# A change to a kernel

A Trainium2 kernel in raw Bass. Each change is traced through the code before it is run; then its result is given, and at the end why.

## The inputs

From the reference program:

~~~python
D_MODEL = 1024
BATCH = 1
SEQ = 256
DEPTH = 1
CHUNK = 64
RET_HEADS = 4
RET_DK = 128
RET_DV = 256
RET_QK_WIDTH = RET_HEADS * RET_DK
RET_V_WIDTH = RET_HEADS * RET_DV
LRU_WIDTH = 1024
LRU_BLOCKS = 4
LRU_BLOCK = LRU_WIDTH // LRU_BLOCKS
LRU_CONV = 4
LRU_C = 8.0
LRU_MIN_RAD = 0.9
LRU_MAX_RAD = 0.999
D_FF = 3 * D_MODEL
FFN_CONV = 3
ROPE_BASE = 10000.0
RMS_EPS = 1e-6
GN_EPS = 1e-6
IN_SIZES = (RET_QK_WIDTH, RET_QK_WIDTH, RET_V_WIDTH, RET_V_WIDTH,
            LRU_WIDTH, LRU_WIDTH, D_MODEL, D_MODEL)
D_IN = sum(IN_SIZES)
SPLIT_POINTS = tuple(sum(IN_SIZES[:i + 1]) for i in range(len(IN_SIZES) - 1))
DEPTH_2 = 2
D_MIX = D_MODEL
GLA_HEADS = 4
GLA_DV = 64
GLA_DK = GLA_DV // 2
GLA_GATE_RANK = 16
GLA_TAU = 16.0
GLA_CHUNK = 64
CONV_CH = D_MIX // 4
CONV_WIDTH = 31
SWA_Q_HEADS = 8
SWA_KV_HEADS = 2
SWA_HEAD_DIM = 64
SWA_WINDOW = 128
SWA_BLOCK = 128
D_FF_2 = 2816
LN_EPS = 1e-5
_drawn_inputs = setup_inputs
def setup_inputs(seed=0):
    out = dict(first_inputs(seed))
    for name, value in second_inputs(seed + 1).items():
        if name != "x":
            out[name + "_2"] = value
    return out
def setup_inputs(seed=0):
    import zlib
    import numpy as np
    out = dict(_drawn_inputs(seed))
    spreads = {}
    factors = {'merge_gate_b': 8.0,
     'ret_gn_w': 4.042,
     'lru_b_r': 52.164,
     'lru_b_i': 29.375,
     'ffn_conv_b': 2.881,
     'conv_ln_b_2': 3.617,
     'lru_conv_b': 3.187,
     'norm2_w': 2.786}
    for name, (base, spread) in spreads.items():
        noise = np.random.default_rng([zlib.crc32(name.encode()), seed]).standard_normal(out[name].shape)
        drawn = base * np.exp(spread * noise) if base else spread * noise
        out[name] = __import__('jax').numpy.asarray(drawn.astype(out[name].dtype))
    for name, factor in factors.items():
        out[name] = (out[name] * factor).astype(out[name].dtype)
    return out
~~~

## The kernel

This version passes the check below. Parts that the changes do not touch are left out, as marked.

~~~python
from contextlib import ExitStack
import numpy as np
import concourse.bass as bass
from concourse import mybir
F32 = mybir.dt.float32
F32R = mybir.dt.float32r
I32 = mybir.dt.int32
U8 = mybir.dt.uint8
ACT = mybir.ActivationFunctionType
ALU = mybir.AluOpType
AX = mybir.AxisListType.X
P = 128
T = 256
TT = T // P
D = 1024
KT = D // P
# ... lines 17 to 22 left out
LAYERS = 2
SWH, SWD = 8, 64
GH, GDK, GDV = 4, 32, 64
TAPS = 31
# ... lines 27 to 46 left out
TOTAL_UNITS = U1_END + LAYERS * UL
QUERY_UNITS = [U1_END + UL * l + UL_MIX + 5 + n for l in range(LAYERS) for n in range(2)]
# ... lines 49 to 61 left out
(ST_GLA, ST_CVAR, ST_L) = range(3)
DOWN_KG = ((0, 1, 2, 3, 4, 5), (5, 0, 1, 2, 3, 4))
WIDE_ORDER = ((0, 0), (1, 0), (0, 1), (1, 1))
MIX_ROWS = (0, 2, 3, 1)
HELD = 3
GATE_UNITS = [U1_END + UL * l + UL_MIX for l in range(LAYERS)]
def tail_passes(units):
    both, last = units[:-HELD], units[-HELD:]
    return [(c, t) for c in both for t in range(TT)] + [(c, t) for t in range(TT) for c in last]
def head_passes(units):
    first, both = units[:HELD], units[HELD:]
    return [(c, t) for t in range(TT) for c in first] + [(c, t) for c in both for t in range(TT)]
def pass_counts():
# ... lines 75 to 78 left out
    for l in range(LAYERS):
# ... lines 80 to 84 left out
    done = {key: n + 1 for n, key in enumerate(order)}
    return done, {c: max(done.get((c, t), 0) for t in range(TT)) for c in range(TOTAL_UNITS)}
DONE, USED = pass_counts()
(N_UP1, N_F, N_L) = (0, 1, 2)
NORMS = N_L + 3 * LAYERS
# ... lines 90 to 98 left out
def tables():
    t = {}
    a = np.arange(P)
    t["ident"] = np.eye(P)
    t["means"] = np.stack([np.full(P, 1 / D), np.full(P, 1 / 256)], axis=1)
    t["headsel"] = np.stack([a < 64, a >= 64], axis=1) / 64.0
    t["invf"] = np.power(np.float32(10000.0), -(a % 64).astype(np.float32) / np.float32(64))[:, None]
    t["sgn"] = np.where(a < 64, -1.0, 1.0)[:, None]
    lev = np.zeros((9, P, P))
    mask = np.zeros((LEV, P, P))
    half = (a[:, None] // 64 * 64 + np.arange(64)[None, :])
# ... lines 110 to 112 left out
        after = (a[:, None] > mid[None, :]) & (a[:, None] <= a[None, :])
        before = (a[:, None] > a[None, :]) & (a[:, None] <= mid[None, :])
# ... lines 115 to 118 left out
    mask[LEV - 1] = np.eye(P)
    t["lev"] = (lev / 16.0).transpose(1, 0, 2).reshape(P, -1)
    d = a[:, None] - np.arange(T)[None, :] + P
    alibi = np.where((d >= 0) & (d < P), -d, -1e30)
    t["alibi"] = np.concatenate([alibi, alibi[:, P:]], axis=1)
    i = np.arange(T)
    log_gamma = np.log1p(-np.power(2.0, -5.0 - np.arange(HEADS)))
    seen = (i[:, None] // CH) <= (i[None, :] // CH)
    dec = np.exp(log_gamma[:, None, None] * np.abs(i[:, None] - i[None, :])) * seen * DK ** -0.5
    t["ret"] = np.concatenate([dec[:, :P, :], dec[:, P:, P:]], axis=2).transpose(1, 0, 2).reshape(P, -1)
    names, at, parts = {}, 0, []
    for k, v in t.items():
        names[k] = (at, at + v.shape[1])
        at += v.shape[1]
        parts.append(v.astype(np.float32))
    near = np.take_along_axis(mask[1:], np.broadcast_to(half, (LEV - 1, P, 64)), axis=2)
    return names, np.concatenate(parts, axis=1), near.transpose(1, 0, 2).reshape(P, -1).astype(np.float32)
# ... lines 136 to 138 left out
def after(eng, s, n, e=0):
    if not isinstance(e, int):
        eng.wait_ge(s, e + n)
    elif n + e > 0:
        eng.wait_ge(s, n + e)
def build(nc, io, out):
    with ExitStack() as ctx:
        def sb(name, shape, dt=F32, scope=ctx):
            return scope.enter_context(nc.sbuf_tensor(name, shape, dt))
        def sem(name):
            return ctx.enter_context(nc.semaphore(name))
        x_t = sb("x_t", [P, TT, D])
        hn = sb("hn", [P, KT, T])
# ... lines 152 to 154 left out
        b_hi, b_lo = sb("b_hi", [P, KT, T], F32R, scope=bs), sb("b_lo", [P, KT, T], F32R, scope=bs)
        bs.close()
        diag = sb("diag", [P, 32, P])
# ... lines 158 to 214 left out
        up = sb("up", [P, 2, T + TAPS - 1], scope=m2)
# ... lines 216 to 228 left out
        stream = [ctx.enter_context(nc.psum_tensor(f"stream{n}", [P, 512], F32)) for n in range(3)]
        psm = ctx.enter_context(nc.psum_tensor("psm", [P, 4, 512], F32))
        ps7 = ctx.enter_context(nc.psum_tensor("ps7", [P, 512], F32))
# ... lines 232 to 246 left out
        op_ready, op_hi_ready, op_split = sem("op_ready"), sem("op_hi_ready"), sem("op_split")
# ... lines 248 to 256 left out
        half_done, pv_full, pt_full, pt_free = (sem(n) for n in ("half_done", "pv_full", "pt_full", "pt_free"))
# ... lines 258 to 261 left out
        up_ready, diag_loaded, dve_tap, pe_taps, gla_full, gla_free, ss_ready, ss_exp, p_ready = (sem(n) for n in (
            "up_ready", "diag_loaded", "dve_tap", "pe_taps", "gla_full", "gla_free", "ss_ready", "ss_exp", "p_ready"))
# ... lines 264 to 274 left out
        def xt_bank(t, h):
            return psm[:, h, :] if t else (stream[1][:, :], ps7[:, :])[h]
        def up_bank(g, t):
            return (stream[0], stream[1], stream[2], ps7)[2 * (g % 2) + t]
# ... lines 279 to 286 left out
        def _(sp):
            def fill(c, halves):
                s = c % NS
                if c >= NS:
                    sp.wait_ge(w_split, c - NS + 1)
                for dst, src in halves(raw[s]):
                    sp.dma_start(dst, src).then_inc(raw_loaded[s], 16)
            def load_gain(row, i):
                if i > N_F:
                    sp.wait_ge(x_ready, x_count(i - 1, 1, 1))
                sp.dma_start(gain[:, :], row.broadcast_to([P, D])).then_inc(gain_loaded, 16)
# ... lines 298 to 305 left out
            def interleaved(first, second):
                return lambda r: [(r[:, :, SWD * (2 * j + g):SWD * (2 * j + g) + SWD], src[:, :, SWD * j:SWD * j + SWD])
                                  for j in range(2) for g, src in enumerate((first, second))]
            sp.dma_start(x_t[:, :, :], io["x"][0].rearrange("(t p) d -> p t d", p=P)).then_inc(x_loaded, 16)
            w_in = rows(io["w_in"][0])
# ... lines 311 to 316 left out
            for name in ("lru_w_r", "lru_w_i"):
                fill(c, plain(io[name][0].rearrange("b (k p) n -> p (b k) n", p=P)))
# ... lines 319 to 322 left out
            for name in ("w_ret_o", "w_lru_o"):
                for i in range(4):
                    fill(c, plain(rows(io[name][0])[:, :, UC * i:UC * i + UC]))
                    c += 1
            for n, m in WIDE_ORDER:
                fill(c, wide_plain(rows(io["w_out"][0])[:, 4 * m:4 * m + 4, 512 * n:512 * n + 512]))
                c += 1
            w_up = rows(io["ffn_w_up"][0])
            for j in range(NF1):
                fill(U1_UP + j, pair(w_up[:, :, j * P:j * P + P], w_up[:, :, j * P + DFF1:j * P + DFF1 + P]))
                if j == 3:
                    load_gain(io["norm_f_w"].rearrange("(o d) -> o d", o=1), N_F)
# ... lines 335 to 341 left out
            down(U1_DOWN, io["ffn_w_down"][0], NF1)
            def ffn(c, l, f, i):
                g_rows, u_rows = rows(io["ffn_w_gate_2"][l, f]), rows(io["ffn_w_up_2"][l, f])
                for j in range(NF2):
                    g, k = UC * (j // 2), 4 * (j % 2)
                    fill(c + j, wide_up(g_rows[:, k:k + 4, g:g + UC], u_rows[:, k:k + 4, g:g + UC]))
                    if j == 8:
                        load_gain(io["norm_g_2"][l, 4 * f + 1:4 * f + 2, :], i)
                    if f == 0 and j in (12, 14, 16, 18):
                        n = 4 * (j - 12)
                        sp.wait_ge(unit_used, USED[c - UL + UL_WOUT + 3 if l else U1_UP - 1])
                        sp.dma_start(diag[:, n:min(n + 8, TAPS), :], io["conv_diag"][:, l, n:min(n + 8, TAPS), :]).then_inc(diag_loaded, 16)
                down(c + NF2, io["ffn_w_down_2"][l, f], NF2)
            for l in range(LAYERS):
                c0 = U1_END + UL * l
                ffn(c0, l, 0, N_L + 3 * l)
                c = c0 + UL_MIX
                wi = rows(io["w_in_2"][l])
                fill(c, lambda r: [(r[:, 0:4, 0:16], wi[:, 0:4, 768:784]), (r[:, 4:8, 0:16], wi[:, 4:8, 768:784])])
                for n, col in enumerate((0, 784, 1040, 1808)):
# ... lines 362 to 365 left out
                for n, col in enumerate((256, 512)):
                    fill(c + 7 + n, plain(wi[:, :, col:col + UC]))
                for u, m in enumerate(MIX_ROWS):
                    src = rows(io["w_out_2"][l])
                    fill(c + 9 + u, lambda r, src=src, m=m: [(deep(r)[:, n:n + 1, :], src[:, 2 * m + n:2 * m + n + 1, :])
                                                             for n in range(2)])
                sp.wait_ge(psm_full, PSM_1 + PSM_L * l + PSM_CROSS + 1)
                load_gain(io["norm_g_2"][l, 3:4, :], N_L + 3 * l + 1)
                ffn(c0 + UL_UP_B, l, 1, N_L + 3 * l + 2)
            for t in range(TT):
                for h in range(2):
                    sp.wait_ge(x_ready, x_count(NORMS - 1, t, h))
                    sp.dma_start(out[0, t * P:t * P + P, 512 * h:512 * h + 512], halve(x_t, t, h)).then_inc(out_stored, 16)
            sp.wait_ge(out_stored, 4 * 16)
        @block.gpsimd
        def _(pool):
# ... lines 382 to 406 left out
            for l in range(LAYERS):
# ... lines 408 to 411 left out
                nc.gpsimd.memset(up[:, :, 0:TAPS - 1], 0.0).then_inc(zeroed, 1)
# ... lines 413 to 424 left out
                tile_roots(True, l < LAYERS - 1)
        @block.scalar
        def _(act):
# ... lines 428 to 439 left out
            def hi(c):
                if c >= TOTAL_UNITS:
                    return
                s = c % NS
                act.wait_ge(raw_loaded[s], loads(c))
                if c >= NS:
                    act.wait_ge(unit_used, USED[c - NS])
                n = 16 if c in GATE_UNITS else UC
                nc.scalar.activation(w_hi[s][:, :, 0:n], raw[s][:, :, 0:n], ACT.Copy).then_inc(w_hi_ready, 1)
            def norm_hi():
                for k in range(KT):
                    count["normed"] += 1
                    act.wait_ge(normed, count["normed"])
                    nc.scalar.activation(a_hi[:, k, :], hn[:, k, :], ACT.Copy).then_inc(a_hi_ready, 1)
# ... lines 454 to 479 left out
            def operand_hi(dst, src, ready, used=0):
                act.wait_ge(*ready)
                if used:
                    act.wait_ge(unit_used, USED[used - 1])
                nc.scalar.activation(dst, src, ACT.Copy).then_inc(op_hi_ready, 1)
            def op(n):
                return op_ready, n
            act.dma_start(keep[:, 0:NFIRST], io["table"][:, 0:NFIRST]).then_inc(ident_loaded, 16)
            act.dma_start(sq[:, 0:2, :].rearrange("p a b -> p (a b)"), io["vec_rows"]).then_inc(vecs_loaded, 16)
            act.dma_start(pos_i, io["positions"].broadcast_to([P, T])).then_inc(small_loaded, 16)
            act.dma_start(sink_row[:, :], io["sink_row"]).then_inc(small_loaded, 16)
            act.dma_start(w2aug[:, :, :].rearrange("p l n -> p (l n)"), io["gate2"]).then_inc(small_loaded, 16)
# ... lines 492 to 495 left out
            act.dma_start(masks_f32, io["masks"]).then_inc(late_loaded, 16)
            act.dma_start(keep[:, NFIRST:NKEEP], io["table"][:, NFIRST:NKEEP]).then_inc(late_loaded, 16)
# ... lines 498 to 508 left out
            act.dma_start(hn[:, 0:6, :].rearrange("p k n -> p (k n)"),
                          io["table"][:, COLS["ret"][0]:COLS["ret"][1]]).then_inc(late_loaded, 16)
# ... lines 511 to 615 left out
            for d in range(6):
                hi(U1_DOWN + d + 3)
            x_half_square(5, 0, 0)
            x_half_square(6, 1, 0)
            for d in range(6, 9):
                hi(U1_DOWN + d + 3)
            x_half_square(7, 0, 1)
            hi(U1_END)
            turned_hi(N_F, 0, 2, 0)
            hi(U1_END + 1)
            x_half_square(8, 1, 1)
            x_square(N_F, 0, 1 / 16)
            hi(U1_END + 2)
            turned_hi(N_F, 1, 2, 0)
            x_square(N_F, 1, 1 / 16)
            def ffn(c0, f):
# ... lines 632 to 634 left out
                for j in range(NF2):
# ... lines 636 to 642 left out
                    hi(c0 + j + 3)
                    if j % 2 == 0 and g:
                        pair_hi(g - 1)
                for d in range(6):
                    hi(c0 + NF2 + d + 3)
# ... lines 648 to 651 left out
                for d in range(6, 9):
                    hi(c0 + NF2 + d + 3)
            def norm_of(f):
                return 1 + 3 * (f // 2) + 2 * (f % 2)
            def between(i, last, scale, group=None, col=None, next_scale=None):
                y_square(last, 0, 1, scale)
                hi(last + 1)
                if group is not None:
                    turned_hi(i, 0, group, col)
                hi(last + 2)
                y_square(last, 1, 1, scale)
                if group is not None:
                    x_square(i, 0, next_scale)
                hi(last + 3)
                if group is not None:
                    turned_hi(i, 1, group, col)
                    x_square(i, 1, next_scale)
            for l in range(LAYERS):
# ... lines 670 to 673 left out
                between(N_L + 3 * l, cm - 1, 1 / 16, 2 + l, 16, 1 / 32)
# ... lines 675 to 683 left out
                def turned_probabilities(b, banks):
                    act.wait_ge(pt_full, 2 * l + b + 1)
                    for m, at in enumerate((8 * b, 8 * b + 4, 2 * SWH + 4 * b)):
                        ins = nc.scalar.activation(pt[:, at:at + 4, :], banks[m].rearrange("p (n i) -> p n i", n=4), ACT.Copy)
                    ins.then_inc(pt_free, 1)
                hi(cm + 3)
                act.wait_ge(ps7_full, ps70 + PS7_Z + 1)
                link(nc.scalar.activation(lg[:, 0, :], ps7[:, 0:T], ACT.Abs))
                link(nc.scalar.activation(lg[:, 0, :], lg[:, 0, :], ACT.Exp, scale=-1.0))
                nc.scalar.activation(lg[:, 0, :], lg[:, 0, :], ACT.Ln, bias=one[:, 0:1]).then_inc(ez_ready, 1)
                hi(cm + 4)
# ... lines 695 to 700 left out
                hi(cm + 5)
                act.wait_ge(group_evac, gm + 4)
                nc.scalar.activation(th2[:, :, :], th2[:, :, :], ACT.Tanh, scale=0.5).then_inc(glu_th, 1)
                hi(cm + 6)
                hi(cm + 7)
                act.wait_ge(ps7_full, ps70 + PS7_V + 1)
                nc.scalar.activation(vs[:, :, :], ps7[:, 0:T].rearrange("p (t n) -> p t n", t=TT), ACT.Copy).then_inc(ps7_free, 1)
                act.wait_ge(psm_full, psm0 + PSM_CROSS + 1)
                nc.scalar.activation(s_cross[:, :, :], psm[:, :, 0:P], ACT.Copy).then_inc(psm_free, 1)
                hi(cm + 8)
# ... lines 711 to 713 left out
                for t in range(TT):
                    ins = nc.scalar.activation(vg[:, t, :], stream[(gm + 7) % 3][:, t * T:t * T + T], ACT.Identity,
                                               scale=rs4[:, 2 + t:3 + t])
                ins.then_inc(group_evac, 1)
                hi(cm + 9)
                exponentials(1)
# ... lines 720 to 742 stand in the diff
                y_square(last, 0, 1, 1 / 32)
                hi(last + 1)
                turned_hi(i, 0, 2 + l, 32)
                hi(last + 2)
                y_square(last, 1, 0, 1 / 32, (half_done, TT * l + 2))
                y_square(last, 1, 1, 1 / 32)
                x_square(i, 0, 1 / 16)
                hi(last + 3)
# ... lines 751 to 753 left out
                if l < LAYERS - 1:
                    between(N_L + 3 * l + 2, c0 + UL - 1, 1 / 16, 3 + l, 0, 1 / 16)
                else:
                    between(N_L + 3 * l + 2, c0 + UL - 1, 1 / 16)
        @block.vector
        def _(dve):
# ... lines 760 to 768 left out
            def lo(c):
                if c >= TOTAL_UNITS:
                    return
                s = c % NS
                dve.wait_ge(w_hi_ready, c + 1)
                n = 16 if c in GATE_UNITS else UC
                V.tensor_tensor(w_lo[s][:, :, 0:n], raw[s][:, :, 0:n], w_hi[s][:, :, 0:n].bitcast(F32),
                                ALU.subtract).then_inc(w_split, 1)
            def operand_lo(dst, src, hi_part):
                count["op_lo"] += 1
                dve.wait_ge(op_hi_ready, count["op_lo"])
                V.tensor_tensor(dst, src, hi_part.bitcast(F32), ALU.subtract).then_inc(op_split, 1)
            def inv_rms(p7):
                dve.wait_ge(ps7_full, p7 + 1)
                V.tensor_copy(rb[:, :], ps7[:, T:2 * T]).then_inc(ps7_free, 1)
                dve.wait_ge(ps7_free, p7 + 1)
            def normalise(group, col):
                def lo_tile(k):
                    dve.wait_ge(a_hi_ready, k + 1)
                    V.tensor_tensor(a_lo[:, k, :], hn[:, k, :], a_hi[:, k, :].bitcast(F32),
                                    ALU.subtract).then_inc(a_split, 1)
                for k in range(KT):
                    V.scalar_tensor_tensor(out=hn[:, k, :], in0=psm[:, k // 2, k % 2 * T:k % 2 * T + T],
# ... lines 792 to 834 left out
            def angles(n):
                two_pi = 2 * np.pi
# ... lines 837 to 839 left out
                shift, offset = ((0.0, 0.0), (0.25, np.pi / 2))[n]
# ... lines 841 to 861 left out
            for u in range(4):
                lo(u + 2)
                dve.wait_ge(swapped, 2 * u + 2)
                V.tensor_copy(qk_raw[:, 2 * u:2 * u + 2, :], pair2(stream[u % 3][:, :])).then_inc(group_evac, 1)
# ... lines 866 to 873 left out
            for n in range(4):
# ... lines 875 to 884 left out
                V.tensor_copy(v_ret[:, :, UC * n:UC * n + UC], pair2(stream[u % 3][:, :])).then_inc(group_evac, 1)
                if n == 3:
# ... lines 887 to 889 left out
                    V.tensor_copy(sinks[:, :, :], ps7[:, 0:LAYERS * 16].rearrange("p (l n) -> p l n", l=LAYERS)).then_inc(ps7_free, 1)
# ... lines 891 to 898 left out
            for n in range(4):
# ... lines 900 to 902 left out
                V.tensor_copy(xl[:, 2 * n:2 * n + 2, 3:3 + T], pair2(stream[u % 3][:, :])).then_inc(group_evac, 1)
# ... lines 904 to 914 left out
            for n in range(4):
# ... lines 916 to 918 left out
                V.tensor_copy(y_lru[:, 2 * n:2 * n + 2, :], pair2(stream[u % 3][:, :])).then_inc(group_evac, 1)
# ... lines 920 to 924 left out
                if n == 2:
                    dve.wait_ge(stat_full, ST_RMEAN + 1)
                    V.tensor_copy(var8[:, :], ps7[:, 0:8]).then_inc(mean_ready, 1)
                if n < 3:
                    tap = 2 - n
# ... lines 930 to 951 left out
            for n in range(4):
# ... lines 953 to 955 left out
                V.scalar_tensor_tensor(out=g_ret[:, 2 * n:2 * n + 2, :], in0=g_ret[:, 2 * n:2 * n + 2, :], scalar=1.0,
                                       in1=pair2(stream[u % 3][:, :]), op0=ALU.add, op1=ALU.mult).then_inc(group_evac, 1)
                if n == 0:
                    dve.wait_ge(stat_full, ST_RVAR + 1)
                    V.tensor_scalar(var8[:, :], ps7[:, 0:8], RMS_EPS, None, ALU.add).then_inc(var8_ready, 1)
# ... lines 961 to 1013 left out
            for n in range(4):
# ... lines 1015 to 1020 left out
                V.tensor_tensor(dst, dst, pair2(stream[g % 3][:, :]), ALU.mult).then_inc(group_evac, 1)
            for n in range(4):
# ... lines 1023 to 1026 left out
                V.tensor_tensor(dst, dst, pair2(stream[g % 3][:, :]), ALU.mult).then_inc(group_evac, 1)
# ... lines 1028 to 1144 left out
            def between(i, last, at, group=None, col=None, next_eps=None):
                squared = y_squares(i)
                two_halves(0, 0, squared + 3, 4 * RMS_EPS)
                at[0].append(gained(0, 1, squared + 3))
                residual(i, 0, at[0])
                lo(last + 1)
                if group is not None:
                    turned_lo(i, 0, group, col)
                lo(last + 2)
                if group is not None:
                    next_variance(i, 0, next_eps)
                two_halves(0, 1, squared + 4, 4 * RMS_EPS)
                at[1].append(gained(1, 1, squared + 4))
                residual(i, 1, at[1])
                lo(last + 3)
                if group is not None:
                    turned_lo(i, 1, group, col)
                    next_variance(i, 1, next_eps)
            for l in range(LAYERS):
# ... lines 1164 to 1171 left out
                def bank(n):
                    return stream[(gm + n) % 3]
                def conv(first, to):
                    dve.wait_ge(up_ready, l + 1)
                    for tap in range(first, to):
                        acc = (yc[:, 0, :], yc_sum[:, :])[tap % 2]
                        x, w = up[:, 0, tap:tap + T], vec("conv_w", 2 * tap)
                        if tap > 1:
                            dve.wait_ge(dve_tap, TAPS * l + tap - 1)
                        if tap == 0:
                            ins = V.tensor_scalar(acc, x, w, vec("conv_b", 0), ALU.mult, ALU.add)
                        elif tap == 1:
                            ins = V.tensor_scalar(acc, x, w, None, ALU.mult)
                        else:
                            ins = V.scalar_tensor_tensor(out=acc, in0=x, scalar=w, in1=acc, op0=ALU.mult, op1=ALU.add)
                        ins.then_inc(dve_tap, 1)
# ... lines 1188 to 1235 left out
                V.scalar_tensor_tensor(out=lg[:, 1, :], in0=ps7[:, 0:T], scalar=0.0, in1=lg[:, 0, :],
# ... lines 1237 to 1255 left out
                V.scalar_tensor_tensor(out=up[:, :, TAPS - 1:TAPS - 1 + T], in0=th2[:, :, :], scalar=1.0,
# ... lines 1257 to 1267 left out
                conv(0, 6)
# ... lines 1269 to 1271 left out
                lo(cm + 9)
                conv(6, 14)
# ... lines 1274 to 1279 stand in the diff
                dve.wait_ge(group_evac, gm + 9)
# ... lines 1281 to 1287 stand in the diff
                                                 in1=psm[:, 3, f * T:f * T + T], op0=ALU.mult, op1=ALU.mult)
                ins.then_inc(gla_free, 1)
                dve.wait_ge(gla_free, 2 * l + 2)
# ... lines 1291 to 1313 stand in the diff
                                                 in1=cbank[:, T:2 * T], op0=ALU.mult, op1=ALU.mult)
                link(ins)
                for f in range(2):
                    ins = V.tensor_scalar(yc[:, f, :], yc[:, f, :], vec("ln_b", f), 0.5, ALU.add, ALU.mult)
                ins.then_inc(silu_in, 1)
# ... lines 1319 to 1324 stand in the diff
                at = [[gained(0, 0, squared + 1)]]
                two_halves(0, 0, squared + 2, RMS_EPS)
                at[0].append(gained(0, 1, squared + 2))
                residual(i, 0, at[0])
                lo(last + 1)
                turned_lo(i, 0, group, 32)
                lo(last + 2)
# ... lines 1332 to 1336 left out
                lo(last + 3)
# ... lines 1338 to 1340 left out
                if l < LAYERS - 1:
                    between(N_L + 3 * l + 2, c0 + UL - 1, at, group + 1, 0, 4 * RMS_EPS)
                else:
                    between(N_L + 3 * l + 2, c0 + UL - 1, at)
        @block.tensor
        def _(pe):
            passed = {"n": 0}
            def mm(dst, lhs, rhs, start, stop):
                return nc.tensor.matmul(dst, lhs, rhs, start=start, stop=stop, skip_group_check=True)
            def split_unit(c):
                pe.wait_ge(w_split, c + 1)
            def end_pass(ins, c, t=0):
                passed["n"] += 1
                assert DONE[c, t] == passed["n"], (c, t)
                ins.then_inc(unit_used, 1)
            def feature_major(s, dst, tiles, hi_t, lo_t, first, last, kts=range(KT), ready=None):
                for n, (lhs, at) in enumerate(tiles):
                    for k in kts:
# ... lines 1359 to 1361 left out
                        begin, end = first and n == 0 and k == kts[0], last and n == len(tiles) - 1 and k == kts[-1]
# ... lines 1363 to 1379 left out
            def wide_pass(c, t, dst, hi_t, lo_t, ks, first, last, ready=None):
# ... lines 1381 to 1383 left out
                for n, k in enumerate(ks):
                    if ready:
                        ready(k)
                    begin, end = first and n == 0, last and n == len(ks) - 1
# ... lines 1388 to 1390 left out
                end_pass(ins, c, t)
            def deep_pass(c, t, hi_t, lo_t, ks, first, last, ready, between):
# ... lines 1393 to 1395 left out
                for n in range(2):
                    cols = slice(512 * n, 512 * n + 512)
                    for j, k in enumerate(ks):
                        ready(k)
# ... lines 1400 to 1410 stand in the diff
                    for n in range(4):
                        k = 4 * h + n
                        ins = nc.tensor.transpose(xt_bank(t, h)[:, n * P:n * P + P], src[:, t, k * P:k * P + P], ident)
# ... lines 1414 to 1419 left out
            def inverse_rms(rstd):
                for t in range(TT):
                    ins = mm(ps7[:, T + t * P:T + t * P + P], rstd[:, t:t + 1].broadcast_to([P, P]), ident, t == 0, t == 1)
# ... lines 1423 to 1438 left out
            for n in range(4):
                ins = nc.tensor.transpose(stream[2][:, n * P:n * P + P], staged[:, n, :], ident)
            ins.then_inc(vecs_turned, 1)
            def project(c, g, bank, hi_t, lo_t, ready=None):
# ... lines 1443 to 1445 left out
                end_pass(feature_major(c % NS, bank, BOTH[1:2], hi_t, lo_t, False, True), c)
            for u in range(8):
                if u < 4:
                    project(u, u, stream[u % 3], a_hi, a_lo, (lambda k: pe.wait_ge(a_split, k + 1)) if u == 0 else None)
                else:
                    split_unit(u)
                    bank_free(u)
                    end_pass(token_major(u % NS, stream[u % 3], 0, UC, 0, True), u)
                if u == 4:
# ... lines 1455 to 1457 left out
                    mm(ps7[:, 0:LAYERS * 16], ones_row[:, :], sink_row[:, :], True, True).then_inc(ps7_full, 1)
            for u in range(8, 20):
                project(u, u, stream[u % 3], a_hi, a_lo)
# ... lines 1461 to 1475 left out
                if u in (13, 16):
# ... lines 1477 to 1481 left out
                    for t in range(TT):
                        for h in range(HEADS):
                            for d in range(2):
                                ins = mm(ps7[:, 4 * t + h:4 * t + h + 1], src[:, 2 * h + d, t * P:t * P + P], means[:, 1:2],
# ... lines 1486 to 1501 left out
            for m in range(2):
                c = U1_RG + m
                split_unit(c)
                for n in range(4):
                    g = G1_RG + 4 * m + n
                    bank_free(g)
                    ins = feature_major(c % NS, stream[g % 3], BOTH, b_hi, b_lo, True, True, kts=(2 * n, 2 * n + 1))
                    if n < 3:
                        ins.then_inc(rg_done, 1)
                end_pass(ins, c)
            for n in range(8):
                project(U1_GATES + n, G1_GATES + n, stream[(G1_GATES + n) % 3], a_hi, a_lo)
            pe.wait_ge(op_split, 2)
            for n in range(4):
                project(U1_RETO + n, G1_RETO + n, stream[(G1_RETO + n) % 3], b_hi, b_lo)
            pe.wait_ge(op_split, 3)
            for n in range(4):
                project(U1_LRUO + n, G1_LRUO + n, stream[(G1_LRUO + n) % 3], a_hi, a_lo)
            def out_ready(k):
                pe.wait_ge(op_split, 4 + k // 2)
            for c, t in tail_passes(range(U1_OUT, U1_UP)):
# ... lines 1523 to 1525 left out
                wide_pass(c, t, y_bank(t, n), b_hi, b_lo, range(4 * m, 4 * m + 4), m == 0, m == 1, out_ready)
            turn(N_UP1, 1, y_gain)
            for j in range(NF1):
                project(U1_UP + j, G1_UP + j, stream[(G1_UP + j) % 3], a_hi, a_lo, a_ready(N_UP1, 1) if j == 0 else None)
            def down(c0, nf, split, f, next_turn):
                for c, t in tail_passes(range(c0, c0 + 12)):
                    n, kg = (c - c0) // 6, DOWN_KG[(c - c0) // 6][(c - c0) % 6]
                    first, last = (c - c0) % 6 == 0, (c - c0) % 6 == 5
                    if (c, t) == (c0 + 11, 1) and next_turn:
                        next_turn()
                    wide_pass(c, t, y_bank(t, n), h_hi, h_lo, range(4 * kg, min(4 * kg + 4, nf)), first, last,
# ... lines 1537 to 1562 left out
            for l in range(LAYERS):
# ... lines 1564 to 1569 left out
                def bank(n):
                    return stream[(gm + n) % 3]
# ... lines 1572 to 1603 left out
                taken = {"n": 0}
                def conv_taps(n):
                    pe.wait_ge(up_ready, l + 1)
                    pe.wait_ge(diag_loaded, 4 * 16 * (l + 1))
                    pe.wait_ge(ps7_free, ps70 + PS7_CONV)
                    for tap in range(taken["n"], min(taken["n"] + n, TAPS)):
                        ins = mm(ps7[:, T:2 * T], diag[:, tap, :], up[:, 1, tap:tap + T], tap == 0, tap == TAPS - 1)
                        if tap == TAPS - 1:
                            ins.then_inc(ps7_full, 1)
                    taken["n"] = min(taken["n"] + n, TAPS)
                def probabilities(b, banks):
                    pe.wait_ge(p_ready, 2 * l + b + 1)
                    for n in range(12):
                        slot, key, at = (n // 2, n % 2, n // 2) if n < 8 else (n - 8, 2, n - 4)
                        ins = mm(cols(banks[n // 4], n % 4), keys(4 * b + slot, key), ek[:, 0, b, at, :],
# ... lines 1619 to 1627 left out
                def second_half(u):
                    end_pass(feature_major((cm + u) % NS, bank(u), BOTH[1:2], a_hi, a_lo, False, True), cm + u)
                unit(0)
                end_pass(feature_major(cm % NS, bank(0)[0:16, :], [(lambda w, k: w[:, k, 0:16], 0)], a_hi, a_lo, True, True,
# ... lines 1632 to 1638 left out
                for t in range(TT):
                    ins = mm(cols(ps7, t), cols(glr_t[0:17, :], t), w2aug[:, l, :], t == 0, t == 1)
# ... lines 1641 to 1668 left out
                for t in range(TT):
                    ins = nc.tensor.transpose(cols(ps7, t), cols(v_t, t), ident)
                ins.then_inc(ps7_full, 1)
                conv_taps(3)
# ... lines 1673 to 1678 left out
                conv_taps(2)
# ... lines 1680 to 1684 left out
                end_pass(token_major((cm + 7) % NS, bank(7), 0, 256, 0, True, (1,)), cm + 7)
# ... lines 1686 to 1704 left out
                conv_taps(6)
                probabilities(0, [psm[:, m, :] for m in range(3)])
                def window_out():
                    for h in range(SWH):
                        f, part = h // 2, slice(SWD * (h % 2), SWD * (h % 2) + SWD)
                        half, j = h // 4, h % 4
                        slot = 4 * (j // 2) + 2 * (j % 2) + half
                        at = (f % 2) * T
                        v = slice(SWD * half, SWD * half + SWD)
                        to = stream[f // 2]
                        mm(to[part, at:at + P], vs[:, 0, v], pt[:, 16 + slot, :], f % 2 == 0, False)
                        for t in range(TT):
                            ins = mm(to[part, at + P:at + T], vs[:, t, v], pt[:, 2 * slot + t, :], False,
                                     f % 2 == 1 and t == 1)
                    ins.then_inc(pv_full, 1)
                cbank = stream[2]
# ... lines 1721 to 1724 left out
                        at = 4 * t + 2 * f
                        ins = mm(gla_out[:, at:at + 2], cols(sq2[:, f, :], t), headsel, at == 0, at == 6)
                ins.then_inc(stat_full, 1)
# ... lines 1728 to 1734 stand in the diff
                        for h in range(2):
                            at, part = 4 * t + 2 * f + h, slice(GDV * h, GDV * h + GDV)
# ... lines 1737 to 1742 stand in the diff
                    pe.wait_ge(yc_ready, l + 1)
                    for f in range(2):
                        ins = mm(cbank[:, T:2 * T], means[:, 1:2].broadcast_to([P, P]), yc[:, f, :], f == 0, f == 1)
                    ins.then_inc(conv_full, 1)
                def conv_variance():
# ... lines 1748 to 1752 left out
                def conv_root():
                    pe.wait_ge(conv_rstd, l + 1)
                    for t in range(TT):
                        ins = mm(cols(cbank, TT + t), rstd2[:, t:t + 1].broadcast_to([P, P]), ident, t == 0, t == 1)
# ... lines 1757 to 1769 stand in the diff
    from concourse.bass_utils import run_bass_kernel_spmd as run
    def rows(name, *index):
        return np.asarray(inputs[name])[index].reshape(-1, P)
    vec_rows = np.zeros((P, 4, VCOL), np.float32)
# ... lines 1774 to 1781 left out
    for l in range(LAYERS):
        for name, src in (("norm", "norm_g_2"), ("conv_w", "conv_w_2"), ("conv_b", "conv_b_2"), ("ln_g", "conv_ln_g_2"),
                          ("ln_b", "conv_ln_b_2"), ("gla_g", "gla_norm_g_2")):
            r = rows(src, l)
            vec_rows[VL[name]:VL[name] + len(r), 2 + l] = r
    gate2 = np.concatenate([np.asarray(inputs["gla_w_gate2_2"]), np.asarray(inputs["gla_b_gate_2"])[:, None]], axis=1)
    sink = np.asarray(inputs["swa_sinks_2"]).reshape(LAYERS, 2, 2, 2).transpose(0, 2, 3, 1).reshape(LAYERS, 1, 8)
    diag = np.zeros((P, LAYERS, TAPS, P), np.float32)
    diag[np.arange(P), :, :, np.arange(P)] = np.asarray(inputs["conv_w_2"])[..., P:].transpose(2, 0, 1)
    sent = {
        "conv_diag": diag,
        "table": TABLE, "masks": MASKS, "vec_rows": vec_rows.reshape(P, -1),
        "gate2": np.ascontiguousarray(gate2.transpose(1, 0, 2)).reshape(17, -1),
        "sink_row": np.ascontiguousarray(np.concatenate([sink, sink], axis=-1)).reshape(1, -1),
    }
    for name in ("x", "positions", "w_in", "w_ret_o", "lru_w_r", "lru_w_i", "w_lru_o", "w_out", "ffn_w_up", "ffn_w_down",
                 "ffn_w_gate_2", "ffn_w_up_2", "ffn_w_down_2", "w_in_2", "w_out_2", "norm_f_w", "norm_g_2"):
        sent[name] = np.ascontiguousarray(inputs[name])
    nc = bacc.Bacc("TRN2", target_bir_lowering=False, num_devices=1)
    io = {name: nc.dram_tensor(f"in_{name}", a.shape, mybir.dt.from_np(a.dtype), kind="ExternalInput").ap()
          for name, a in sent.items()}
    out = nc.dram_tensor("out", (1, T, D), F32, kind="ExternalOutput").ap()
    build(nc, io, out)
    result = run(nc, [{f"in_{name}": a for name, a in sent.items()}], core_ids=[0])
    return result.results[0]["out"]
~~~

## The check

Each version is built for the chip and then run in the instruction-level simulator with its race detector on. The run must end, and the outputs must be finite and agree with the reference within bounds. A version can fail by a data race, a semaphore race, a deadlock, NaN or inf, wrong values, a read of memory that it has not written, or a refusal by the build. The simulator fills memory that was never written with NaN and refuses most reads of bytes that still belong to an earlier tile.

## Change 1, to the kernel above

~~~diff
--- before.py
+++ after.py
@@ -720,23 +720,23 @@
                 act.wait_ge(gla_full, 2 * l + 1)
                 nc.scalar.activation(sq2[:, :, :], pair2(psm[:, 3, :]), ACT.Square).then_inc(og_sq, 1)
                 nc.scalar.activation(og[:, :, :], pair2(psm[:, 3, :]), ACT.Copy).then_inc(gla_free, 1)
+                hi(cm + 10)
                 turned_probabilities(0, [psm[:, m, :] for m in range(3)])
-                hi(cm + 10)
                 act.wait_ge(group_evac, gm + 9)
                 nc.scalar.activation(th2[:, :, :], gr[:, :, :], ACT.Tanh, scale=0.5).then_inc(gr_th, 1)
                 turned_probabilities(1, [stream[m][:, :] for m in (2, 0, 1)])
+                hi(cm + 11)
+                operand_hi(b_hi[:, 0:2, :], hn[:, 0:2, :], op(op0 + 1))
                 act.wait_ge(ps7_full, ps70 + PS7_CONV + 1)
                 nc.scalar.activation(yc[:, 1, :], ps7[:, T:2 * T], ACT.Identity,
                                      bias=vecs[:, 2 + l, VL["conv_b"] + 1:VL["conv_b"] + 2]).then_inc(ps7_free, 1)
-                hi(cm + 11)
-                operand_hi(b_hi[:, 0:2, :], hn[:, 0:2, :], op(op0 + 1))
                 for m in range(2):
                     operand_hi(b_hi[:, 4 + 2 * m:6 + 2 * m, :].rearrange("p f n -> p (f n)"), stream[m][:, :], (pv_full, l + 1))
                 act.wait_ge(centred, l + 1)
                 nc.scalar.activation(th2[:, :, :], yc[:, :, :], ACT.Square).then_inc(yc_sq, 1)
-                hi(cm + 12)
                 act.wait_ge(silu_in, l + 1)
                 nc.scalar.activation(th2[:, :, :], yc[:, :, :], ACT.Tanh).then_inc(silu_th, 1)
+                hi(cm + 12)
                 operand_hi(b_hi[:, 2:4, :], hn[:, 2:4, :], op(op0 + 2))
                 i, last = N_L + 3 * l + 1, cm + 12
                 y_square(last, 0, 0, 1 / 32, (half_done, TT * l + 1))
@@ -1274,6 +1274,7 @@
                 dve.wait_ge(group_evac, gm + 8)
                 read_pair(8, gr[:, :, :], 1.0)
                 softmax_scale(1)
+                conv(14, 18)
                 dve.wait_ge(stat_full, st0 + ST_GLA + 1)
                 V.tensor_scalar(var8[:, :], psm[:, 3, 0:8], RMS_EPS, None, ALU.add).then_inc(var8_ready, 1)
                 lo(cm + 10)
@@ -1281,7 +1282,7 @@
                 dve.wait_ge(gr_th, l + 1)
                 V.scalar_tensor_tensor(out=gr[:, :, :], in0=th2[:, :, :], scalar=1.0, in1=gr[:, :, :],
                                        op0=ALU.add, op1=ALU.mult).then_inc(gate_ready, 1)
-                conv(14, 20)
+                conv(18, 24)
                 dve.wait_ge(gla_full, 2 * l + 2)
                 for f in range(2):
                     ins = V.scalar_tensor_tensor(out=og[:, f, :], in0=og[:, f, :], scalar=vec("gla_g", f),
@@ -1291,23 +1292,22 @@
                 dve.wait_ge(gate_ready, l + 1)
                 V.scalar_tensor_tensor(out=hn[:, 0:2, :], in0=og[:, :, :], scalar=0.5, in1=gr[:, :, :],
                                        op0=ALU.mult, op1=ALU.mult).then_inc(op_ready, 1)
-                conv(20, 24)
+                conv(24, 27)
                 lo(cm + 11)
                 operand_lo(b_lo[:, 0:2, :], hn[:, 0:2, :], b_hi[:, 0:2, :])
-                for m in range(2):
-                    operand_lo(b_lo[:, 4 + 2 * m:6 + 2 * m, :].rearrange("p f n -> p (f n)"), stream[m][:, :],
-                               b_hi[:, 4 + 2 * m:6 + 2 * m, :].rearrange("p f n -> p (f n)"))
-                conv(24, TAPS)
+                conv(27, TAPS)
                 cbank = stream[2]
                 dve.wait_ge(dve_tap, TAPS * (l + 1))
                 dve.wait_ge(ps7_free, ps70 + PS7_CONV + 1)
                 V.tensor_tensor(yc[:, 0, :], yc[:, 0, :], yc_sum[:, :], ALU.add).then_inc(yc_ready, 1)
+                for m in range(2):
+                    operand_lo(b_lo[:, 4 + 2 * m:6 + 2 * m, :].rearrange("p f n -> p (f n)"), stream[m][:, :],
+                               b_hi[:, 4 + 2 * m:6 + 2 * m, :].rearrange("p f n -> p (f n)"))
                 dve.wait_ge(conv_full, 2 * l + 1)
                 dve.wait_ge(yc_ready, l + 1)
                 V.tensor_tensor(yc[:, :, :], yc[:, :, :], over2(cbank[:, T:2 * T]), ALU.subtract).then_inc(centred, 1)
                 dve.wait_ge(stat_full, st0 + ST_CVAR + 1)
                 V.tensor_scalar(var2[:, :], cbank[:, 0:2], LN_EPS, None, ALU.add).then_inc(centred_var, 1)
-                lo(cm + 12)
                 dve.wait_ge(conv_full, 2 * l + 2)
                 for f in range(2):
                     ins = V.scalar_tensor_tensor(out=yc[:, f, :], in0=yc[:, f, :], scalar=vec("ln_g", f),
@@ -1319,6 +1319,7 @@
                 dve.wait_ge(silu_th, l + 1)
                 V.scalar_tensor_tensor(out=hn[:, 2:4, :], in0=th2[:, :, :], scalar=1.0, in1=yc[:, :, :],
                                        op0=ALU.add, op1=ALU.mult).then_inc(op_ready, 1)
+                lo(cm + 12)
                 operand_lo(b_lo[:, 2:4, :], hn[:, 2:4, :], b_hi[:, 2:4, :])
                 i, last, squared = N_L + 3 * l + 1, cm + 12, y_squares(N_L + 3 * l + 1)
                 dve.wait_ge(gain_loaded, 16 * i)
@@ -1400,11 +1401,12 @@
                         mm(y_bank(t, n), hi_t[:, k, tok], h[:, j, cols], first and j == 0, False)
                         mm(y_bank(t, n), hi_t[:, k, tok], l[:, j, cols], False, False)
                         ins = mm(y_bank(t, n), lo_t[:, k, tok], h[:, j, cols], False, last and j == 1)
-                    if last and n == 0:
-                        ins.then_inc(half_done, 1)
-                    if n == 0 and between:
-                        between()
-                end_pass(ins, c, t)
+                        if n + j == 2:
+                            end_pass(ins, c, t)
+                        elif last and (n, j) == (0, 1):
+                            ins.then_inc(half_done, 1)
+                        if between[2 * n + j]:
+                            between[2 * n + j]()
             def turn(i, t, src):
                 for h in range(2):
                     pe.wait_ge(x_ready, x_count(i, t, h))
@@ -1728,7 +1730,6 @@
                 conv_taps(6)
                 pe.wait_ge(group_evac, gm + 9)
                 probabilities(1, [stream[m][:, :] for m in (2, 0, 1)])
-                conv_taps(TAPS)
                 pe.wait_ge(rstd8_ready, l + 2)
                 for f in range(2):
                     for t in range(TT):
@@ -1737,6 +1738,7 @@
                             ins = mm(cols(gla_out[part, :], TT * f + t), rstd8[:, at:at + 1].broadcast_to([P, GDV]), ident,
                                      f + t == 0, f + t == 2)
                 ins.then_inc(gla_full, 1)
+                conv_taps(TAPS)
                 pe.wait_ge(pt_free, 2 * l + 2)
                 window_out()
                 def conv_mean():
@@ -1757,13 +1759,13 @@
                     ins.then_inc(conv_full, 1)
                 def branch_ready(k):
                     pe.wait_ge(op_split, 7 + 4 * l + 1 + MIX_ROWS.index(k // 2))
-                conv_steps = {1: conv_mean, 2: conv_variance, 3: conv_root}
+                conv_steps = {(0, 0): conv_mean, (0, 3): conv_variance, (1, 1): conv_root}
                 for step, (c, t) in enumerate(tail_passes(range(cm + 9, cm + 13))):
                     m = MIX_ROWS[c - cm - 9]
                     if (c, t) == (cm + 12, 1):
                         turn(i + 1, 0, x_t)
                     deep_pass(c, t, b_hi, b_lo, range(2 * m, 2 * m + 2), c == cm + 9, c == cm + 12, branch_ready,
-                              conv_steps.get(step))
+                              {n: conv_steps.get((step, n)) for n in range(4)})
                 ffn(c0 + UL_UP_B, 2 * l + 1, i + 2, (lambda: turn(i + 2, 0, x_t)) if l < LAYERS - 1 else None)
 def kernel(**inputs):
     import concourse.bacc as bacc
~~~

### Trace

1. The hunks in the diff's order.
- ACT, `hi(cm + 10)` moves ahead of `turned_probabilities(0, ...)`: `raw`, `w_hi`, `raw_loaded`, `unit_used`, `w_hi_ready`.
- ACT, `hi(cm + 11)` and the `b_hi[:, 0:2, :]` operand move ahead of the `ps7` evacuation into `yc[:, 1, :]`: `op_ready`, `op_hi_ready`, `ps7_full`, `ps7_free`.
- ACT, `hi(cm + 12)` moves behind the Tanh that increments `silu_th`.
- DVE, the taps are regrouped to 14-18, 18-24, 24-27 and 27-31: `yc[:, 0, :]`, `yc_sum`, `dve_tap`.
- DVE, the two `stream[m]` low parts move behind `yc_ready`; `lo(cm + 12)` moves behind the last `op_ready`.
- PE, `deep_pass` increments inside the inner loop and calls `between[2 * n + j]`.
- PE, `conv_taps(TAPS)` moves behind the `rstd8` matmuls: `ps7`, `gla_full`.
- PE, the `conv_steps` keys become (0,0), (0,3) and (1,1): bank `stream[2]`.

2. Does `deep_pass` still increment once per pass? `ks` is `range(2 * m, 2 * m + 2)`, so the trips (n, j) are (0,0), (0,1), (1,0), (1,1). `n + j == 2` holds only at (1,1), the last trip, where `end_pass` gets the final `ins`. `half_done` fires at (0,1), the last matmul for n=0, as before. The two never share an instruction, and each increment is attached before the `between` call of its own trip. The dictionary has keys 0 to 3, so every lookup works. The assert in `end_pass` sees the same order, because the pass list is unchanged.

3. Pass order: `tail_passes(range(cm+9, cm+13))` with HELD = 3 gives (9,0), (9,1), (10,0), (11,0), (12,0), (10,1), (11,1), (12,1), units relative to cm. Now `conv_mean` runs after trip 0 of step 0, `conv_variance` after trip 3 of step 0, and `conv_root` after trip 1 of step 1.

4. Can `conv_mean`, now earlier, block PE for ever? Step 0 first needs `op_split` 8+4l, the `b_lo[:, 0:2, :]` part, and `lo(cm + 9)`. DVE issues both before its `yc_ready` add. That add waits for `dve_tap` 31(l+1) and for `ps7_free`. ACT provides the latter after `operand_hi(b_hi[:, 0:2, :]...)`, which needs `op_ready` op0+1. DVE makes that after `gla_full` 2l+2, which PE now signals before `conv_taps(TAPS)`. The chain is gla_out, op_ready, b_hi, conv evacuation, yc_ready, conv_mean: no link returns to PE's later passes.

5. Had gla stayed behind the taps, the new ACT order would still have no cycle, since the taps need only `up_ready`, `diag_loaded` and an earlier `ps7_free`. Is the gla move itself safe? The `rstd8` matmuls wait for `rstd8_ready` l+2, which follows `var8_ready` and so the read of `psm[:, 3, 0:8]`. DVE reaches `var8_ready` after `conv(14, 18)`, whose waits are on its own `up_ready` and `dve_tap` only. `ps7_full` loses no place, since the passed-over block increments only `gla_full`. Closed.

6. `conv_variance` lies at the end of step 0; its own waits are left out. Its squares come from ACT's `yc_sq`, after `centred`. DVE reaches `centred` after `conv_full` 2l+1 and after the two moved low parts. Those wait for `op_hi_ready` from ACT, which waits for `pv_full` l+1. PE signalled that in `window_out()`, before step 0. ACT comes to those operands straight after the conv evacuation, so nothing there waits for step 1.

7. `conv_root` waits for `conv_rstd`, derived from `centred_var`, which DVE issues after `ST_CVAR`. Both come from work finished before step 1. With `lo(cm + 12)` gone from that stretch, DVE goes directly to `conv_full` 2l+2. Was the removed wait protecting `yc` between `centred` and the `ln_g` loop? The root depends on the variance, the variance on ACT's squares, and those on `centred`; so `conv_full` 2l+2 orders that read. The removed wait was not the one that ordered it.

8. Does `hi(cm + 12)` moving later deadlock? NS is on a left-out line. If it is 3, `hi` waits for USED[cm+9], the end of step 1; if 4, for cm+8. ACT first waits for `silu_in`, which needs `conv_root` in the middle of step 1, already released by ACT's `yc_sq`. After the root, step 1 has no new wait: its operands are the same `b` rows. Then `hi(cm + 12)` runs, and `lo(cm + 12)` needs it after `silu_th`, which ACT issued earlier. PE first wants unit cm+12 at step 4. Steps 2 and 3 need `lo(cm + 10)`, `lo(cm + 11)` and `op_split` 9+4l, 10+4l, all earlier on DVE. Step 4 needs `op_split` 11+4l: DVE writes `hn[:, 2:4, :]`, does `lo(cm + 12)`, then takes `op_hi_ready`; ACT does `hi(cm + 12)` and then that operand. The orders agree.

9. Do the counted semaphores keep their meaning? `op_hi_ready` and `op_split` still count rows 0:2, 4:6, 6:8, 2:4, matching `MIX_ROWS = (0, 2, 3, 1)`. `w_hi_ready` and `w_split` still rise in the order 10, 11, 12. `hi(cm + 10)` earlier needs at most USED[cm+7] for NS = 3. ACT had already read group gm+7 from `stream[(gm + 7) % 3]`, so that unit is past its matmuls. Its load needs `lo(cm + 7)`, while DVE's `lo(cm + 9)` precedes its wait for `gm + 8`. `hi(cm + 11)` needs cm+8 at NS = 3, whose group gm+9 gate precedes `probabilities(1)`; ACT has consumed that result.

10. Tap arithmetic: 0-6, 6-14, 14-18, 18-24, 24-27, 27-31 cover 31 taps once. Tap 14 waits for `dve_tap` 31l+13, tap 30 for 31l+29, each two back on the same accumulator parity. The add waits for the full 31(l+1). The VectorE page of the Trainium skill warns that the drain does not make a same-engine read after write safe, and these waits supply the order.

11. PSUM conflicts: could `conv_mean` into `stream[2]` meet a reader? The last reader, `turned_probabilities(1, ...)`, incremented `pt_free` to 2l+2, which PE waits for before `window_out()`. Late DVE reads of `stream[0]` and `stream[1]` meet only ACT: the low part of m waits for ACT's part of m, so ACT may hold `stream[1]` while DVE reads `stream[0]`. The PSUM page of the Trainium skill forbids two engines in one bank and quadrant, and these are different banks.

12. Would the interleaved conv matmuls clear an open y group? `y_bank` is left out. In the old order variance and root, which write the same `stream[2]`, ran after both tokens' y groups had opened by the end of step 1. A y bank in `stream[2]` would have lost its bits then, so the earlier position adds no alias.

13. `th2`: the gate Tanh is read by DVE before `gate_ready`. Square waits for `centred`, later on DVE. The final Tanh waits for `silu_in`, which follows `conv_root` and hence PE's read of the squares. `turn(i + 1, 0, x_t)` into `stream[1]` and `ps7` stays at the last pass, after every `op_split` wait covering the DVE reads.

14. Weighing: no certain fault was found. The riskiest new access is `conv_mean` in step 0 with ACT's evacuation moved behind `op_ready`; it closes because `ins.then_inc(gla_full, 1)` now precedes `conv_taps(TAPS)` and DVE's `yc_ready` add precedes the `stream[m]` low parts. The residual doubt lies in left-out waits. The forecast is a pass.

Verdict before the run: it passes the check (chance of passing: 87 in 100).

### Result

The version failed with a data race.

~~~text
RaceCondition: Single-core race (core 0)
WRITE(b_lo) without proper synchronization with prior op READ(diag) which is PE instruction #4974, but this WRITE is only synchronized with PE instructions through #4972.
Prior Instruction I-10647 :  PE Matmult out=[dt.float32@ps7_set+256:[[512, 128], [1, 256]]] in=[dt.float32@up_set+304:[[572, 128], [1, 256]], dt.float32@diag_set+2304:[[4096, 128], [1, 128]]] start_tensor_calc=False stop_tensor_calc=False tile_size=(128, 128) tile_position=(0, 0) 
Current Instruction I-4036 : DVE TensorTensor wait:S[op_hi_ready]>=8 out=[dt.float32r@b_lo_set:[[2048, 128], [1, 512]]] in=[dt.float32@hn_set:[[2048, 128], [1, 512]], dt.float32@b_hi_set:[[2048, 128], [1, 512]]] op=AluOpType.subtract  update:S[op_split]++1
~~~

## Trying a fix

The prior op reads `diag_set+2304`, tap 18, at PE #4974; DVE's current write is `operand_lo(b_lo[:, 0:2, :], ...)`, ordered only through PE #4972. `bs.close()` precedes `diag`, so `diag` likely reuses `b_hi` and `b_lo`: `b_lo` then starts at diag element 2048, and its first 512 cover taps 16 to 19. The change moved ACT's `b_hi[:, 0:2, :]` operand ahead of its CONV wait on `ps7_full`, and `gla_full` ahead of `conv_taps(TAPS)`. Hence `op_hi_ready` 8 no longer covers the last taps. DVE must wait for the final tap itself. A wait there keeps ACT's moves; `b_hi` rows 0:2 cover taps 0 to 3, read before `gla_full`. Rows 4:8 and 2:4 follow ACT's CONV wait, so they need none.

~~~diff
--- before.py
+++ after.py
@@ -1295,4 +1295,5 @@
                 conv(24, 27)
                 lo(cm + 11)
+                dve.wait_ge(ps7_full, ps70 + PS7_CONV + 1)
                 operand_lo(b_lo[:, 0:2, :], hn[:, 0:2, :], b_hi[:, 0:2, :])
                 conv(27, TAPS)
~~~

Tap 30 increments `ps7_full`, and PE's matmuls complete in order, so the wait covers every read of `diag`. PE reaches that tap straight after `gla_full`, before any wait for `op_split`, so no cycle appears. No count changes, and later `ps7_full` increments follow the counted one on PE. The remaining risk is a second alias behind the moved ACT or DVE lines, in left-out allocations or waits. Chance of passing: 80 in 100.

The patched version passed the check.

The run confirms that the added wait closes the reported race and adds no deadlock; the patched version was not run on a chip. The patch cures the fault, since `ps7_full` rises at the last tap that reads `diag`. It gives up overlap: `operand_lo` and `conv(27, TAPS)` on DVE now wait for PE's last tap. That `diag` starts where `b_hi` did was guessed over left-out lines; the message's pair bears out that it shares bytes with `b_lo`. That `b_hi` rows 0:2 meet only taps 0 to 3 rests on the same guess. The try's "must wait for the final tap" is stronger than the hazard: the write needs only the taps that share its bytes to be read, and `ps7_full` is the printed signal that covers them.

## Why change 1 failed

Bytes shared through a closed scope may be written only after every read that still needs the other tenant's present contents. The rule comes from `bs.close()` ahead of `diag = sb("diag", [P, 32, P])`. Before the change two things protected these lines: `conv_taps(TAPS)` preceded the `gla_full` increment, and ACT waited for `ps7_full` before `operand_hi(b_hi[:, 0:2, :], ...)`.

A chip is exposed too: the Trainium skill's big-picture page calls unsynchronised access to the same memory a real hazard. Whether timing would spoil a value there was not tested.

The trace in hindsight. Step 5 went wrong. It asked whether moving `ins.then_inc(gla_full, 1)` ahead of `conv_taps(TAPS)` is safe, checked only the waits of the `rstd8` matmuls and the count of `ps7_full`, and closed. It assumed the taps read nothing that later work overwrites. Step 14 then named that very order as the line that closes the risk.

Step 1 never listed `diag`, `up` or `b_lo` for the moved taps and operands. Step 4 followed the chain from `gla_full` to `b_hi` as a deadlock question only, not as an ordering question for memory.

The evidence was printed: `scope=bs` on `b_hi` and `b_lo`, then `bs.close()` before `diag`. The printed tap calls ahead of the `rstd8` matmuls, 3+2+6+6, make 17 taps, too few to cover the bytes of `b_lo[:, 0:2, :]`.

To carry over. When a change moves an increment ahead of reads on the same queue, or moves a write or an operation that releases one ahead of a wait, list the buffers whose reads the increment or the wait used to cover, including ones that share bytes through a closed scope, and check that each later writer of those bytes is still ordered after them.
